# Conditioned transformer block with attention and a bidirectional S5 state-space layer

A Trainium2 kernel in raw Bass, and a series of changes to it. Each change is traced through the code, then its result is given.

The PE runs 36 weight stages of eight units each. The sync engine streams weight chunks into the four slots of `raw`, and the scalar and vector engines split each chunk into high and low parts. Beside 16 of these stages, conditioning weights stream through the two slots of `araw`, and the PE sums them in PSUM bank 4 with `ada_chunk`. The Pool engine prepares 16 S5 quarters, loading `par`, copying powers into `pw` and building `bbf`, `bbb` and the two ends of `ce`, from which the vector engine and the PE make the tables. All order between engines comes from semaphores: loads add 16, compute instructions add 1, and each slot's refill waits for a count that marks its contents as used.

## The inputs

The reference program's inputs, by name, type and shape:

~~~text
x_prompt: float32 [1, 128, 2048]
x_sample: float32 [1, 128, 2048]
cache_l0_k: float32 [1, 128, 16, 128]
cache_l0_v: float32 [1, 128, 16, 128]
state_l1_s5: float32 [1, 2, 2, 128, 64]
c: float32 [1, 2048]
c_ctx: float32 [2048]
l0_norm_g: float32 [2048]
l0_w_ada: float32 [2048, 6144]
l0_b_ada: float32 [6144]
l0_w_in: float32 [2048, 8192]
l0_rpb: float32 [16, 15, 31]
l0_w_out: float32 [2048, 2048]
l1_norm_g: float32 [2048]
l1_w_ada: float32 [2048, 6144]
l1_b_ada: float32 [6144]
l1_w_in: float32 [2048, 4096]
l1_a_re: float32 [2, 128, 64]
l1_a_im: float32 [2, 128, 64]
l1_log_dt: float32 [2, 128]
l1_b_re: float32 [2, 128, 64, 16]
l1_b_im: float32 [2, 128, 64, 16]
l1_c_re: float32 [2, 128, 16, 64]
l1_c_im: float32 [2, 128, 16, 64]
l1_d: float32 [2048]
l1_w_glu: float32 [2048, 2048]
l1_b_glu: float32 [2048]
l1_w_out: float32 [2048, 2048]
final_norm_g: float32 [2048]
~~~

## The kernel

This version passes the check below. Parts that the changes do not touch are left out, as marked.

~~~python
import math
from contextlib import ExitStack
import concourse.bass as bass
from concourse import mybir
import numpy as np
F32 = mybir.dt.float32
F32R = mybir.dt.float32r
ALU = mybir.AluOpType
ACT = mybir.ActivationFunctionType
AX = mybir.AxisListType.X
P = 128
D = 2048
KT = D // P
NS = 2
BN = 512
CK = 4
NCK = KT // CK
NH = 16
HB = BN // P
EPS = 1e-6
QSCALE = float(P) ** -0.5
GRID_W, NA_COLS, NA_ROWS = 64, 16, 8
NEG = -1e30
S5G, S5P, S5C = 128, 64, 16
CH = 4
NCH = P // CH
M2 = NS * NCH
NW = 4
NR = 16
GW = 2 * NR
NDL = 2 * CH - 1
NQ = 4 * NW
GQ = 2 * NR // 4
B_IN0, B_OUT0, B_IN1, B_GLU, B_OUT1, B_END = 0, 16, 20, 28, 32, 36
A_EARLY = 8
UB = 2 * NCK
NU = B_END * UB
AHEAD = 3
TG = KT // 2
STAGES = (B_IN0, B_OUT0, B_IN1, B_GLU, B_OUT1)
def table_units(n):
    if n < 12:
        steps = ((1, 3, 4, 7, 8), (11, 14, 15, 17, 18), (18, 21, 22, 27, 28))[n % 3] if n else (4, 6, 7, 9, 10)
        return tuple(UB * 4 * (n // 3) + u for u in steps)
    steps = ((2, 5, 6, 8, 9), (9, 11, 12, 14, 15), (16, 18, 19, 21, 22), (23, 25, 26, 28, 29))[n - 12]
    return tuple(UB * B_OUT0 + u for u in steps)
ROUND = 1.5 * 2.0 ** 23
TWO_PI_HI = 6.28125
TWO_PI_LO = 2 * math.pi - TWO_PI_HI
def ada_beside(b):
    if 0 <= b < 12:
        return 8 + b
    if B_OUT0 <= b < B_OUT0 + 4:
        return 20 + b - B_OUT0
    return None
S5_BESIDE = (("u", 0, UB * 22 + 1, 2), ("S", 0, UB * 22 + 3, 9), ("u", 1, UB * 23 + 4, 2), ("S", 1, UB * 23 + 6, 9),
             ("u", 2, UB * 25 + 2, 2))
SCAN_FROM = (UB * 23 + 4, UB * 24 + 7)
SCAN_LAG = 20
def s5_beside(k):
    return next(((step, w, k - first) for step, w, first, n in S5_BESIDE if first <= k < first + n), (None, 0, 0))
def is_gate(a):
    return a % 12 >= 8
def fins(b):
    return sum(1 + is_gate(ada_beside(x)) for x in range(b) if ada_beside(x) is not None)
def fin_bank(b):
    return 4 if b == B_IN1 else 7
def ada_order(b):
    return sum(ada_beside(x) is not None for x in range(b))
def build(nc, d):
    with ExitStack() as ctx:
        K = 1024
        def at(name, shape, off, dt=F32):
            return nc.alloc_sbuf_tensor_at(name, shape, dt, offset=16512 + off)
        def sem(name):
            return ctx.enter_context(nc.semaphore(name))
# ... lines 77 to 82 left out
        X = at("X", [P, NS, D], 112 * K)
        gate = at("gate", [P, NS, D], 128 * K)
        WA = at("WA", [P, NS, D], 144 * K)
# ... lines 86 to 122 left out
        bands = at("bands", [P, 4, 2, NDL, S5C], ar + 27 * K + 256)
        pw = at("pw", [P, 2, 2, CH, GQ], ar + 30 * K + 768)
        dm = at("dm", [P, 4, 2, S5C], ar + 31 * K + 256)
        tmp = at("tmp", [P, 18, S5G], 128 * K)
        btab2 = at("btab2", [P, NR, 2, P], 48 * K)
        btab3 = at("btab3", [P, NR, 2, P], 0)
        bth = at("bth", [P, 2, NR // 2, 2, P], 64 * K)
        ctab0 = at("ctab0", [P, 4, 2, CH, GQ, S5C], 32 * K)
        ctab1 = at("ctab1", [P, 4, 2, CH, GQ, S5C], 48 * K)
        kd = at("kd", [P, 2, NR, P], 16 * K)
        hy = at("hy", [P, 2, 2, 2 * GW, NCH], 80 * K)
# ... lines 134 to 147 left out
        Y = at("Y", [P, NS, D], 112 * K)
# ... lines 149 to 151 left out
        ps = ctx.enter_context(nc.psum_tensor("ps", [P, 8, BN], F32))
        band_d = nc.dram_tensor("band_scratch", (NW, 4, 4, 2, S5C, NDL * S5C), F32).ap()
        bt_d = nc.dram_tensor("btab_scratch", (NW, P, NR * 2 * P), F32).ap()
        ct_d = nc.dram_tensor("ctab_scratch", (NW, P, 4, 2 * CH * GQ * S5C), F32).ap()
        u_d = nc.dram_tensor("u_scratch", (NS * P, D), F32).ap()
        x_keep = nc.dram_tensor("x_keep", (P, NS * D), F32).ap()
        gate_keep = nc.dram_tensor("gate_keep", (P, NS * D), F32).ap()
        y_d = nc.dram_tensor("y_scratch", (NS * P, D), F32).ap()
        s_const, s_pole, s_par, s_x = sem("const_in"), sem("poles_in"), sem("params_in"), sem("x_in")
        s_raw = [sem(f"raw_in{i}") for i in range(4)]
        s_araw = [sem(f"araw_in{i}") for i in range(2)]
        s_hi, s_lo, s_wused = sem("w_hi"), sem("w_lo"), sem("w_used")
        s_ada0, s_ada1 = sem("ada_early_used"), sem("ada_used")
        s_cz, s_cond, s_adasb = sem("cond_zero"), sem("cond_ready"), sem("ada_sb")
        s_adaE, s_adaEout = sem("ada_early_fin"), sem("ada_early_out")
        s_adafin, s_adaout, s_bg = sem("ada_fin"), sem("ada_out"), sem("bgate_in")
        s_evA, s_evV = sem("acc_evacuated_act"), sem("acc_evacuated_dve")
        s_tp, s_taff, s_xhi, s_xlo = sem("t_pe"), sem("t_affine"), sem("x_hi"), sem("x_lo")
        s_dve, s_pool = sem("dve_order"), sem("pool_order")
        s_ang, s_exp, s_pow, s_pw = sem("s5_angles"), sem("s5_exp"), sem("s5_powers"), sem("quarter_powers")
        s_btm, s_btT, s_bs = sem("b_table"), sem("b_tr"), sem("b_staged")
        s_bsout = [sem(f"b_stored{i}") for i in range(2)]
        s_ctm, s_ends, s_bbm = sem("c_table"), sem("c_ends"), sem("bb_ready")
        s_ctout, s_dm, s_f = sem("c_stored"), sem("skip_in"), sem("s5_factors")
        s_band, s_bandsb, s_bandd, s_bandout = sem("band_pe"), sem("band_sb"), sem("band_d"), sem("band_stored")
# ... lines 177 to 199 left out
        def utf(w):
            return (utf01, utf23)[w // 2][:, w % 2]
        def wait_evacuated(eng, b):
            if b < B_OUT0:
                eng.wait_ge(s_evA, NS * (b + 1))
            elif b < B_IN1:
                eng.wait_ge(s_evV, NS * (b - B_OUT0 + 1))
            elif b < B_GLU:
                eng.wait_ge(s_evA, NS * (B_OUT0 + b - B_IN1 + 1))
            else:
                eng.wait_ge(s_evV, NS * (B_IN1 - B_OUT0 + b - B_GLU + 1))
        def chain(eng, s):
            n = [0]
            def mark(ins):
                n[0] += 1
                ins.then_inc(s, 1)
                eng.wait_ge(s, n[0])
            return mark
        @block.sync
        def _(sp):
            for name, dst in (("condT", condT), ("ident", ident), ("perm", perm), ("selbc", selbc),
                              ("sel2", sel2), ("bT", bT), ("gT", gT)):
                sp.dma_start(dst[:], d[name]).then_inc(s_const, 16)
            for e in range(A_EARLY * NCK):
                if e >= 4:
                    sp.wait_ge(s_ada0, e - 3)
                sp.dma_start(raw[:, e % 4], d["wada"][e // NCK, :, e % NCK]).then_inc(s_raw[e % 4], 16)
            def half_b_table(n):
                if n == 0:
                    for half in range(2):
                        sp.wait_ge(s_bsout[half], 16 * NQ)
                    sp.wait_ge(s_ctout, 16 * NQ)
                    sp.wait_ge(s_bandout, 128 * NW)
                    sp.wait_ge(s_ada1, NCK * ada_order(B_END))
                if n >= 2:
                    sp.wait_ge(s_S, NR // 2 * (n - 1))
                half = NR // 2 * 2 * P
                sp.dma_start(bth[:, n % 2].rearrange("p r i c -> p (r i c)"),
                             bt_d[n // 2, :, n % 2 * half:(n % 2 + 1) * half]).then_inc(s_bth[n % 2], 16)
                if n == 3:
                    sp.dma_start(btab2[:].rearrange("p r i c -> p (r i c)"), bt_d[2]).then_inc(s_bt[0], 16)
            def load_tables():
                def y_tables(w):
                    sp.dma_start((ctab0, ctab1)[w % 2][:].rearrange("p q i t g c -> p q (i t g c)"), ct_d[w]).then_inc(s_ct[w % 2], 16)
                    for e in range(2):
                        for s in range(CH):
                            p0 = e * CH * S5C + s * S5C
                            k0 = (CH - 1 - s) * S5C
                            sp.dma_start(kd[p0:p0 + S5C, w % 2, :, e * 64:e * 64 + 64],
                                         band_d[w, :, :, e].rearrange("q j c k -> c (q j) k")[:, :, k0:k0 + 64]).then_inc(s_kd[w % 2], 16)
                sp.wait_ge(s_wused, UB * B_GLU - 4)
                sp.dma_start(btab3[:].rearrange("p r i c -> p (r i c)"), bt_d[3]).then_inc(s_bt[1], 16)
                sp.wait_ge(s_kdz, 1)
                for w in range(NW):
                    if w == 1:
                        sp.wait_ge(s_S, NR * NW)
                    if w >= 2:
                        sp.wait_ge(s_y, 4 * (w - 1))
                    y_tables(w)
            for g in range(B_END * NCK):
                b, c = g // NCK, g % NCK
                if g in (84, 85, 98, 100):
                    half_b_table((84, 85, 98, 100).index(g))
                if g == B_GLU * NCK:
                    load_tables()
                    sp.wait_ge(s_S, NR * NW)
                if g == B_GLU * NCK + 2:
                    sp.wait_ge(s_y, 4 * NW)
                if g < 4:
                    sp.wait_ge(s_ada0, A_EARLY * NCK - 3 + g)
                else:
                    sp.wait_ge(s_wused, 2 * (g - 3))
                sp.dma_start(raw[:, g % 4], d["w"][b, :, c]).then_inc(s_raw[g % 4], 16)
                b, c = (g - 3) // NCK, (g - 3) % NCK
                if ada_beside(b) is not None:
                    n = NCK * ada_order(b) + c
                    if n >= 2:
                        sp.wait_ge(s_ada1, n - 1)
                    sp.dma_start(araw[:, n % 2], d["wada"][ada_beside(b), :, c]).then_inc(s_araw[n % 2], 16)
            for c in range(NCK):
                sp.wait_ge(s_fin, c + 1)
                cols = slice(c * BN, (c + 1) * BN)
                sp.dma_start(d["y"][:, :, cols].rearrange("s p c -> p s c"), X[:, :, cols]).then_inc(s_out, 16)
            sp.wait_ge(s_out, 64)
        @block.gpsimd
        def _(pool):
            seq = chain(pool, s_pool)
            for name, dst in (("ldt", tmp[:, 0]), ("are", tmp[:, 1]), ("aim", tmp[:, 2])):
                pool.dma_start(dst, d[name]).then_inc(s_pole, 16)
            for st in range(NS):
                pool.dma_start(WA[:, st], d["x"][st]).then_inc(s_x, 16)
            pool.dma_start(dm[:], d["dm"][0]).then_inc(s_dm, 16)
            seq(nc.gpsimd.memset(bbf[:], 0.0))
            seq(nc.gpsimd.memset(bbb[:], 0.0))
            def quarter(n):
                fwd, bwd = slice(0, S5P), slice(S5P, P)
                w, gs = n // 4, slice(n * GQ, (n + 1) * GQ)
                if n >= 1:
                    pool.wait_ge(s_ctm, 2 * n)
                    pool.wait_ge(s_ends, n)
                pool.dma_start(par[:], d["par"][n]).then_inc(s_par, 16)
                pool.wait_ge(s_pow, 1)
                a = apw[:, :, :, gs]
                seq(nc.gpsimd.tensor_copy(pw[fwd, 0], a[fwd][:, :, ::-1][:, :, 1:CH + 1]))
                seq(nc.gpsimd.tensor_copy(pw[bwd, 0], a[bwd][:, :, 0:CH]))
                seq(nc.gpsimd.tensor_copy(pw[fwd, 1], a[fwd][:, :, 1:CH + 1]))
                nc.gpsimd.tensor_copy(pw[bwd, 1], a[bwd][:, :, ::-1][:, :, 0:CH]).then_inc(s_pw, 1)
                pool.wait_ge(s_pw, n + 1)
                if n >= 1 and n % 4 == 0:
                    store_bands(w - 1)
                    pool.dma_start(dm[:], d["dm"][w]).then_inc(s_dm, 16)
                pool.wait_ge(s_bbm, n + 1)
                if n >= 1:
                    pool.wait_ge(s_band, n)
                    pool.wait_ge(s_ctout, 16 * n)
                seq(nc.gpsimd.tensor_copy(bbf[fwd], bb[fwd]))
                seq(nc.gpsimd.tensor_copy(bbb[bwd], bb[bwd]))
                for j in (0, CH + 1):
                    seq(nc.gpsimd.tensor_copy(ce[:, 0, j], par[:, 2]))
                    last = nc.gpsimd.tensor_scalar(ce[:, 1, j], par[:, 3], -1.0, None, ALU.mult)
                    if j == 0:
                        seq(last)
                last.then_inc(s_ends, 1)
                pool.wait_ge(s_ends, n + 1)
                pool.wait_ge(s_ctm, 2 * (n + 1))
                pool.dma_start(ct_d[w, :, n % 4].rearrange("p (i x) -> p i x", i=2),
                               ce[:, :, 1:CH + 1].rearrange("p i t g c -> p i (t g c)")).then_inc(s_ctout, 16)
            def store_bands(w):
                pool.wait_ge(s_bandd, 4 * (w + 1))
                for j in range(4):
                    for e in range(2):
                        p0 = 32 * j + 16 * e
                        pool.dma_start(band_d[w, :, j, e].rearrange("q c k -> c q k"),
                                       bands[p0:p0 + 16, :, e].rearrange("p q k c -> p q (k c)")).then_inc(s_bandout, 16)
            def gate_bias(i):
                pool.dma_start(bgate[:], d["bgate"][i].partition_broadcast(P)).then_inc(s_bg, 16)
            gate_bias(0)
            for hb in range(NH // HB):
                if hb >= 1:
                    pool.wait_ge(s_pv, hb)
                for name, dst in (("bias", bias_b), ("kcT", kc_b), ("vc", vc_b)):
                    pool.dma_start(dst[:], d[name][hb]).then_inc(s_attin, 16)
                if hb == 1:
                    pool.wait_ge(s_adaout, 6)
                    gate_bias(3)
                if hb == 2:
                    pool.wait_ge(s_adaout, 8)
                    gate_bias(4)
                quarter(3 * hb)
                quarter(3 * hb + 1)
                pool.wait_ge(s_evA, NS * (4 * hb + 2))
                pool.dma_start(d["new_k"][:, hb * BN:(hb + 1) * BN], qkvz[:, 1, 0]).then_inc(s_kvout, 16)
                if hb == 0:
                    pool.wait_ge(s_adaout, 2)
                    gate_bias(1)
                quarter(3 * hb + 2)
                pool.wait_ge(s_evA, NS * (4 * hb + 3))
                pool.dma_start(d["new_v"][:, hb * BN:(hb + 1) * BN], qkvz[:, 2, 0]).then_inc(s_kvout, 16)
                if hb == 0:
                    pool.wait_ge(s_adaout, 4)
                    gate_bias(2)
            pool.wait_ge(s_og, 8)
            pool.wait_ge(s_kvout, 16 * 8)
            for st in range(NS):
                pool.dma_start(X[:, st], d["x"][st]).then_inc(s_x2in, 16)
            quarter(12)
            for i in range(1, 4):
                quarter(12 + i)
                pool.wait_ge(s_adaout, 16 + 2 * i)
                gate_bias(4 + i)
            store_bands(NW - 1)
            for half in range(2):
                pool.wait_ge(s_bsout[half], 16 * NQ)
            for w in range(NW):
                for src, dst, ri, sign in ((0, 0, 0, 1.0), (0, 1, 1, 1.0), (1, 0, 1, -1.0), (1, 1, 0, 1.0)):
                    o = coef[:, w, src, dst].rearrange("p (x s) -> p x s", s=NS)
                    power = apw[:, ri, CH, w * GW:(w + 1) * GW].unsqueeze(2).to_broadcast([P, GW, NS])
                    last = nc.gpsimd.tensor_scalar(o, power, sign, None, ALU.mult)
                    if (w, src, dst) != (NW - 1, 1, 1):
                        seq(last)
# ... lines 380 to 386 left out
            pool.dma_start(gate_keep, gate[:].rearrange("p s c -> p (s c)")).then_inc(s_kept, 16)
            seq(nc.gpsimd.memset(utf01[:], 0.0))
            nc.gpsimd.memset(utr[:], 0.0).then_inc(s_zero, 1)
            def store_u(w):
                wait_evacuated(pool, B_IN1 + w)
                for st in range(NS):
                    pool.dma_start(u_d[st * P:(st + 1) * P, w * BN:(w + 1) * BN], ub[:, w % 2, st]).then_inc(s_ubout[w % 2], 16)
                pool.wait_ge(s_ubout[w % 2], 32 * (w // 2 + 1))
            def load_u(w):
# ... lines 396 to 403 left out
                for e in range(2):
                    for t in range(CH):
                        o = u2p[:].rearrange("p v (e t c) -> p v e t c", e=2, t=CH)[:, :, e, t]
                        last = nc.gpsimd.tensor_copy(o, u2[:, t, e].rearrange("p (v c) -> p v c", c=S5C))
                        if (e, t) != (1, CH - 1):
                            seq(last)
                last.then_inc(s_u2p, 1)
                pool.wait_ge(s_u2p, w + 1)
            for w in range(NW):
                store_u(w)
                if w == 3:
                    pool.wait_ge(s_S, 2 * NR)
                    nc.gpsimd.memset(utf23[:], 0.0).then_inc(s_zero, 1)
                    pool.wait_ge(s_zero, 2)
                load_u(w)
            pool.wait_ge(s_wused, UB * B_GLU)
            nc.gpsimd.memset(kd[:], 0.0).then_inc(s_kdz, 1)
            for w in range(NW):
                pool.wait_ge(s_yout[w], 32)
                if w == 0:
                    pool.wait_ge(s_hy, 6)
                    pool.wait_ge(s_hyf, 6)
                cols = slice(w * BN, (w + 1) * BN)
                pool.dma_start(Y[:, :, cols], y_d[:, cols].rearrange("(s p) c -> p s c", s=NS)).then_inc(s_yin[w], 16)
            pool.wait_ge(s_y, 4 * NW)
# ... lines 429 to 443 left out
        def _(pe):
            mm = nc.tensor.matmul
            tr = nc.tensor.transpose
            def ada_chunk(bank, rhs, c):
                for j in range(CK):
                    last = mm(ps[32 * j:32 * j + 32, bank], cT32[:, c * CK + j], rhs[:, j * BN:(j + 1) * BN],
                              start=c == 0, stop=c == NCK - 1)
                return last
            def ada_columns(a, out):
                for i in range(4):
                    last = mm(out[:, 2 * i:2 * i + 2], adasb[:, a % 2, i * P:(i + 1) * P], sel2[:],
                              start=True, stop=True)
                return last
            pe.wait_ge(s_const, 16 * 7)
            pe.wait_ge(s_cond, 1)
            def ada_early(a):
                if a >= 2:
                    pe.wait_ge(s_adasb, a - 1)
                for c in range(NCK):
                    pe.wait_ge(s_raw[c], 16 * (a + 1))
                    last = ada_chunk(4 if a % 2 == 0 else 1, raw[:, c], c)
                    last.then_inc(s_ada0, 1)
            def tables(k):
                for n in range(NQ):
                    units = table_units(n)
                    for half in range(2):
                        if k == units[1] + half:
                            if half == 0:
                                pe.wait_ge(s_btm, 2 * (n + 1))
                                pe.wait_ge(s_xlo, TG * (1 + n // 12))
                                if n >= 3:
                                    pe.wait_ge(s_og, 2 * min(n // 3, 4))
                                if n < 12 and n % 3 == 1:
                                    pe.wait_ge(s_qTsb, 2 * (n // 3 + 1))
                                if n < 12 and n % 3 == 2:
                                    pe.wait_ge(s_kTsb, 2 * (n // 3 + 1))
                                if n >= 1:
                                    pe.wait_ge(s_bandd, n)
                            for r in range(2):
                                for ri in range(2):
                                    c0 = (2 * r + ri) * P
                                    src = bt[:, ri, 4 * half + 2 * r:4 * half + 2 * r + 2].rearrange("p e c -> p (e c)")
                                    last = tr(ps[:, 5 + half, c0:c0 + P], src, ident[:])
                            last.then_inc(s_btT, 1)
                    if k == units[3]:
                        pe.wait_ge(s_ctm, 2 * (n + 1))
                        pe.wait_ge(s_ends, n + 1)
                        pe.wait_ge(s_bs, 2 * n + 1)
                        if n < 12 and n % 3 == 2:
                            pe.wait_ge(s_sub, 3 * (n // 3 + 1))
                        for half in range(2):
                            for ri in range(2):
                                for j in range(4):
                                    lhs = (bbf, bbb)[half][:, ri, 2 * j:2 * j + 2].rearrange("p e c -> p (e c)")
                                    j0 = (0, 2)[half]
                                    rhs = ce[:, ri, j0:j0 + CH].rearrange("p s (j e) c -> p e s j c", e=2)[:, :, :, j]
                                    out = ps[32 * j:32 * j + 32, 5, half * P:(half + 1) * P]
                                    last = mm(out.rearrange("p (e s c) -> p e s c", e=2, c=S5C), lhs, rhs,
                                              start=ri == 0, stop=ri == 1)
                        last.then_inc(s_band, 1)
            for a in range(A_EARLY):
                ada_early(a)
                pe.wait_ge(s_adasb, a + 1)
                last = ada_columns(a, ps[:, 0, 8 * a:8 * a + 8])
            last.then_inc(s_adaE, 1)
# ... lines 509 to 523 left out
            def unit(b, u):
                k0 = UB * b + u
                if b in STAGES:
                    pe.wait_ge(s_xlo, TG * STAGES.index(b) + u + 1)
                if u == 0 and b >= 2:
                    wait_evacuated(pe, b - 2)
                pe.wait_ge(s_lo, k0 + 1)
# ... lines 531 to 539 left out
            def q_or_k(src, dst_bank, s):
                for st in range(NS):
                    for h in range(HB):
                        last = tr(ps[:, dst_bank + st, h * P:(h + 1) * P], src[:, st, h * P:(h + 1) * P], ident[:])
                last.then_inc(s, 1)
            def attention(hb, b, u):
# ... lines 546 to 559 left out
                if (j, u) == (2, 7):
# ... lines 561 to 564 left out
                    for h in range(HB):
                        c = slice(h * P, (h + 1) * P)
                        mm(ps[:, 5, c], qT[:, 0, c], kT[:, 0, c], start=True, stop=True)
                        mm(ps[:, 6, c], qT[:, 1, c], kT[:, 1, c], start=True, stop=True)
                        last = mm(ps[:, 7, c], qT[:, 1, c], kc_b[:, c], start=True, stop=True)
                    last.then_inc(s_sc, 1)
                if (j, u) == (3, 6):
                    pe.wait_ge(s_prob, 3 * (hb + 1))
                    pe.wait_ge(s_bandd, 3 * hb + 3)
                    pe.wait_ge(s_adaout, fins(b))
                    for i in range(3):
                        for h in range(HB):
                            c = slice(h * P, (h + 1) * P)
                            last = tr(ps[:, 5 + i, c], pr[:, i, c], ident[:])
                    last.then_inc(s_pT, 1)
                if (j, u) == (3, 7):
                    wait_evacuated(pe, 4 * hb + 2)
                    pe.wait_ge(s_pTsb, 3 * (hb + 1))
                    for h in range(HB):
                        c = slice(h * P, (h + 1) * P)
                        mm(ps[:, 5, c], pT[:, 0, c], qkvz[:, 2, 0, c], start=True, stop=True)
                        mm(ps[:, 6, c], pT[:, 1, c], qkvz[:, 2, 1, c], start=True, stop=False)
                        last = mm(ps[:, 6, c], pT[:, 2, c], vc_b[:, c], start=False, stop=True)
                    last.then_inc(s_pv, 1)
            def modulation(b, u):
                a0 = ada_beside(b - 1)
                a1 = ada_beside(b)
                if a0 is not None and u == 2:
                    pe.wait_ge(s_adasb, A_EARLY + ada_order(b))
                    if fins(b - 1) > 0:
                        pe.wait_ge(s_adaout, fins(b - 1))
                    if b % 4 == 3 and b < B_OUT0:
                        pe.wait_ge(s_sub, 3 * (b // 4 + 1))
                    elif 4 <= b < B_OUT0:
                        pe.wait_ge(s_pTsb, 3 * (b // 4))
                    if is_gate(a0):
                        last = mm(ps[:, fin_bank(b)], selbc[:, 0], adasb[:, a0 % 2], start=True, stop=True)
                    else:
                        last = ada_columns(a0, ps[:, fin_bank(b)])
                    last.then_inc(s_adafin, 1)
                if a0 is not None and u == 4 and is_gate(a0):
                    pe.wait_ge(s_adaout, fins(b - 1) + 1)
                    mm(ps[:, fin_bank(b)], selbc[:, 1], adasb[:, a0 % 2], start=True, stop=True).then_inc(s_adafin, 1)
                if a1 is not None and u % 2 == 1:
                    c = u // 2
                    if c == 0:
                        pe.wait_ge(s_adasb, A_EARLY + ada_order(b))
                    n = NCK * ada_order(b) + c
                    pe.wait_ge(s_araw[n % 2], 16 * (n // 2 + 1))
                    ada_chunk(4, araw[:, n % 2], c).then_inc(s_ada1, 1)
            def s5_transposed(w, i):
                n = 4 * w + i
                if i == 0:
                    pe.wait_ge(s_u2p, w + 1)
                    if w >= 1:
                        pe.wait_ge(s_STsb, 8 * w)
                if n >= 2:
                    pe.wait_ge(s_uTsb, 2 * (n - 1))
                for v in range(4):
                    src = u2p[:, 4 * (i // 2) + v]
                    out = ps[:, 5 + n % 2, v * P:(v + 1) * P]
                    if i % 2 == 0:
                        last = tr(out, src, ident[:])
                    else:
                        last = mm(out, src, perm[:], start=True, stop=True)
                last.then_inc(s_uT, 1)
            def s5_sums(w, j):
                if j == 0:
                    pe.wait_ge(s_uTsb, 8 * (w + 1))
                    if w == 0:
                        pe.wait_ge(s_adaout, fins(B_END))
                    if w >= 2:
                        pe.wait_ge(s_bt[w - 2], 16)
                for r in (2 * j, 2 * j + 1) if j < NR // 2 else ():
                    n = NR // 2 * w + j
                    if n >= 2 and r % 2 == 0:
                        pe.wait_ge(s_Ssb, n - 1)
                    if w < 2:
                        h = 2 * w + r // 8
                        if r % 8 == 0:
                            pe.wait_ge(s_bth[h % 2], 16 * (w + 1))
                        table = bth[:, h % 2, r % 8]
                    else:
                        table = (btab2, btab3)[w - 2][:, r]
                    for dr, src in ((0, utf(w)[:, r]), (1, utr[:, r])):
                        out = ps[:, (4, 7)[n % 2], r % 2 * 2 * P:(r % 2 + 1) * 2 * P].rearrange("p (i c) -> p i c", i=2)[
                            :, :, dr * S5P:(dr + 1) * S5P]
                        last = mm(out, src, table[:, :, dr * S5P:(dr + 1) * S5P], start=True, stop=True)
                    last.then_inc(s_S, 1)
                if j >= 1:
# ... lines 655 to 682 left out
            for b in range(B_END):
                if b == B_OUT0:
                    pe.wait_ge(s_og, 8)
                if b == B_IN1:
                    pe.wait_ge(s_bandd, NQ)
                    pe.wait_ge(s_bs, 2 * NQ)
                if b == B_GLU:
                    wait_evacuated(pe, B_GLU - 1)
# ... lines 691 to 710 left out
                for u in range(UB):
                    if b in STAGES and u + AHEAD < TG:
                        transposed(STAGES.index(b), u + AHEAD)
                    unit(b, u)
# ... lines 715 to 725 left out
        def _(act):
# ... lines 727 to 730 left out
            def square_sums(src, c, junk, before):
                for st in range(NS):
                    if before + st > 0:
                        act.wait_ge(s_stat, before + st)
                    af(junk(st), src[:, st, c * BN:(c + 1) * BN], ACT.Square,
                       accum_out=stat[:, 24 + NS * c + st:25 + NS * c + st]).then_inc(s_stat, 1)
            def junk_bank(st):
                return ps[:, 2]
            def junk_wa(st):
                return WA[:, st, 0:BN]
            def scale_rows(i, src, dst):
                act.wait_ge(s_rstd, 2 * i + 1)
                af(stat[:, 8 * i + 4:8 * i + 6], stat[:, 8 * i + 2:8 * i + 4], ACT.Sqrt).then_inc(s_stat, 1)
                act.wait_ge(s_rstd, 2 * i + 2)
                for c in range(NCK):
                    cols = slice(c * BN, (c + 1) * BN)
                    for st in range(NS):
                        last = af(dst[:, st, cols], src[:, st, cols], ACT.Copy, scale=stat[:, 8 * i + 6 + st:8 * i + 7 + st])
                    last.then_inc(s_xn, 1)
# ... lines 750 to 755 left out
            def adasb_early(a):
                act.wait_ge(s_ada0, NCK * (a + 1))
                af(adasb[:, a % 2], ps[:, 4 if a % 2 == 0 else 1], ACT.Copy).then_inc(s_adasb, 1)
            def tables(k):
                for n in range(NQ):
                    units = table_units(n)
                    for half in range(2):
                        if k == units[1] + half:
                            if n >= 1:
                                act.wait_ge(s_bsout[half], 16 * n)
                            act.wait_ge(s_btT, 2 * n + half + 1)
                            af(bs[:, half].rearrange("p x c -> p (x c)"), ps[:, 5 + half], ACT.Copy).then_inc(s_bs, 1)
                            c0 = (n % 4 * 2 + half) * BN
                            act.wait_ge(s_bs, 2 * n + half + 1)
                            act.dma_start(bt_d[n // 4, :, c0:c0 + BN], bs[:, half].rearrange("p x c -> p (x c)")).then_inc(s_bsout[half], 16)
                    if k == units[3]:
                        if n >= 4 and n % 4 == 0:
# ... lines 773 to 787 left out
            def split(k):
                g = k // 2
                act.wait_ge(s_raw[g % 4], 16 * (A_EARLY * NCK // 4 + g // 4 + 1))
                if k >= 4:
                    act.wait_ge(s_wused, k - 3)
                src = raw[:, g % 4, (k % 2) * 2 * BN:(k % 2 + 1) * 2 * BN]
                af(whi[:, k % 4].rearrange("p k c -> p (k c)"), src, ACT.Copy).then_inc(s_hi, 1)
# ... lines 795 to 814 left out
            def evacuate_in0(b):
# ... lines 816 to 827 left out
                for st in range(NS):
                    af(qkvz[:, j, st], ps[:, 2 * (b % 2) + st], ACT.Silu if j == 3 else ACT.Copy).then_inc(s_evA, 1)
            def attention(hb, j, u):
                if (j, u) == (1, 3):
# ... lines 832 to 851 left out
            def s5_transposed(w, i):
                act.wait_ge(s_uT, 4 * w + i + 1)
                if i == 0:
                    act.wait_ge(s_zero, 1 + w // 2)
                if i == 1 and w >= 1:
                    act.wait_ge(s_S, NR * w)
                for e in range(2):
                    h = slice(e * M2, (e + 1) * M2)
                    dst = (utf(w) if i % 2 == 0 else utr)[h]
                    dst = dst.rearrange("p (g v) m -> p v g m", g=2)[:, 4 * (i // 2):4 * (i // 2) + 4, :, h]
                    af(dst, ps[h, 5 + i % 2].rearrange("p (v g m) -> p v g m", v=4, g=2), ACT.Copy).then_inc(s_uTsb, 1)
# ... lines 863 to 880 left out
            def s5_backward(w):
                act.wait_ge(s_scan, w + 1)
                act.wait_ge(s_wused, UB * B_GLU)
                if w >= 2:
                    act.wait_ge(s_y, 4 * (w - 1))
                src = sb[:, w % 2].rearrange("p k i x -> p i x k")
                for ri in range(2):
                    dst = hy[S5P:P, w % 2, ri]
                    af(dst[:, :, NCH - 1], h0[S5P:P, w, ri], ACT.Copy)
                    af(dst[:, :, 0:NCH - 1], src[S5P:P, ri, :, 0:NCH - 1][:, :, ::-1], ACT.Copy).then_inc(s_hy, 1)
            def s5_outputs(w):
                if w >= 2:
# ... lines 893 to 907 left out
            for k in range(-4, NU):
# ... lines 909 to 913 left out
                if k >= 0 and u == 0 and ada_beside(b - 1) is not None:
                    a = ada_beside(b - 1)
                    act.wait_ge(s_ada1, NCK * ada_order(b))
                    if ada_order(b) > 2:
                        act.wait_ge(s_adafin, fins(b - 1))
                    af(adasb[:, a % 2], ps[:, 4], ACT.Copy).then_inc(s_adasb, 1)
                if 0 <= b < B_OUT0:
                    attention(b // 4, b % 4, u)
# ... lines 922 to 984 left out
        def _(dve):
# ... lines 986 to 1000 left out
            def mean_squares(i):
                ss_, ms, root, inv = (stat[:, 8 * i + j:8 * i + j + 2] for j in (0, 2, 4, 6))
                dve.wait_ge(s_stat, 9 * i + 8)
                seq(nc.vector.tensor_reduce(ss_, stat[:, 24:32].rearrange("p (c s) -> p s c", s=NS), AX, ALU.add))
                ts(ms, ss_, 1.0 / D, EPS, ALU.mult, ALU.add).then_inc(s_rstd, 1)
                dve.wait_ge(s_stat, 9 * i + 9)
                nc.vector.reciprocal(inv, root).then_inc(s_rstd, 1)
# ... lines 1008 to 1038 left out
            def b_table(n):
                dve.wait_ge(s_par, 16 * (n + 1))
                dve.wait_ge(s_pw, n + 1)
                if n >= 1:
                    dve.wait_ge(s_ends, n)
                    dve.wait_ge(s_btT, 2 * n)
                bre, bim = par[:, 0], par[:, 1]
# ... lines 1046 to 1051 left out
                seq(tt(m2g, fim, bre, ALU.mult))
                tt(bb[:, 1], bb[:, 1], m2g, ALU.add).then_inc(s_bbm, 1)
                dve.wait_ge(s_bbm, n + 1)
                def times(dst, power, v):
                    return tt(dst.rearrange("p (g t c) -> p g t c", t=CH, c=S5C),
                              power.rearrange("p t g -> p g t").unsqueeze(3).to_broadcast([P, GQ, CH, S5C]),
                              v.unsqueeze(2).to_broadcast([P, GQ, CH, S5C]), ALU.mult)
                for ri in range(2):
                    out = bt[:, ri].rearrange("p g k -> p (g k)")
                    times(out, pw[:, 0, 0], bb[:, ri])
                    seq(times(m2[:], pw[:, 0, 1], bb[:, 1 - ri]))
                    tt(out, out, m2[:], ALU.add if ri else ALU.subtract).then_inc(s_btm, 1)
                    dve.wait_ge(s_btm, 2 * n + ri + 1)
            def c_table(n):
# ... lines 1066 to 1068 left out
                def times(dst, power, v):
                    return tt(dst.rearrange("p (t g c) -> p t g c", t=CH, c=S5C),
                              power.unsqueeze(3).to_broadcast([P, CH, GQ, S5C]),
                              v.unsqueeze(1).to_broadcast([P, CH, GQ, S5C]), ALU.mult)
                for ri in range(2):
# ... lines 1074 to 1078 left out
                    else:
                        last = nc.vector.scalar_tensor_tensor(out, out, -1.0, m2[:], ALU.mult, ALU.subtract)
                    last.then_inc(s_ctm, 1)
                    dve.wait_ge(s_ctm, 2 * n + ri + 1)
            def add_diagonals(n):
                dve.wait_ge(s_bandsb, n + 1)
                dve.wait_ge(s_dm, 16 * (n // 4 + 1))
                diag = bands[:, n % 4, :, CH - 1]
                back = ps[:, 5, P:2 * P].rearrange("p (e k c) -> p e k c", e=2, c=S5C)[:, :, CH - 1]
                seq(tt(diag, diag, back, ALU.add))
                tt(diag, diag, dm[:, n % 4], ALU.add).then_inc(s_bandd, 1)
            def tables(k):
                for n in range(NQ):
                    units = table_units(n)
                    if k == units[0]:
                        b_table(n)
                    if k == units[2]:
                        c_table(n)
                    if k == units[4]:
                        add_diagonals(n)
# ... lines 1099 to 1118 left out
            def split(k):
                g = k // 2
                dve.wait_ge(s_hi, k + 1)
                src = raw[:, g % 4, (k % 2) * 2 * BN:(k % 2 + 1) * 2 * BN]
                tt(wlo[:, g % 4, k % 2].rearrange("p k c -> p (k c)"), src,
                   whi[:, k % 4].rearrange("p k c -> p (k c)").bitcast(F32), ALU.subtract).then_inc(s_lo, 1)
            def modulated(i, g):
                n = TG * i + g
                lay = i // 2
                dve.wait_ge(s_tp, n + 1)
                for k in range(2):
                    for st in range(NS):
                        kt = 2 * g + k
                        x = ps[:, 5 + n % 3, (2 * k + st) * P:(2 * k + st + 1) * P]
                        last = ts(x, x, gsT[:, lay, kt, st:st + 1], shT[:, lay, kt, st:st + 1], ALU.mult, ALU.add)
                last.then_inc(s_taff, 1)
            def low(i, g):
                n = TG * i + g
                dve.wait_ge(s_xhi, n + 1)
                tt(xlo[:, 2 * g:2 * g + 2].rearrange("p k s c -> p (k s c)"), ps[:, 5 + n % 3],
                   xhi[:, 2 * g:2 * g + 2].rearrange("p k s c -> p (k s c)").bitcast(F32), ALU.subtract).then_inc(s_xlo, 1)
            def by_head(x):
                return x.rearrange("p (h c) -> p h c", h=HB)
            def over_keys(x):
                return x.unsqueeze(2).to_broadcast([P, HB, P])
# ... lines 1144 to 1188 left out
            def residual(b, lay, buf):
                c0 = b % 4 * BN
                dve.wait_ge(s_wused, UB * (b + 1))
                for st in range(NS):
                    tt(buf[:, st], ps[:, 2 * (b % 2) + st], gate[:, st, c0:c0 + BN], ALU.mult).then_inc(s_evV, 1)
                wait_evacuated(dve, b)
                for st in range(NS):
                    last = tt(X[:, st, c0:c0 + BN], X[:, st, c0:c0 + BN], buf[:, st], ALU.add)
                last.then_inc(s_x2, 1)
                dve.wait_ge(s_x2, b % 4 + 1 + 4 * lay)
# ... lines 1199 to 1214 left out
            def scanned(w):
                fin = sb[:, w % 2, NCH - 1].rearrange("p i (r e s) -> p i e r s", e=2, s=NS)
                for e in range(2):
                    g0 = w * GW + e * NR
                    last = nc.vector.tensor_copy(fs[:, :, g0:g0 + NR], fin[:, :, e, :, 0])
                last.then_inc(s_scan, 1)
            def s5_forward(w):
                dve.wait_ge(s_scan, w + 1)
                dve.wait_ge(s_wused, UB * B_GLU)
                if w >= 2:
                    dve.wait_ge(s_y, 4 * (w - 1))
                src = sb[:, w % 2].rearrange("p k i x -> p i x k")
                for ri in range(2):
                    dst = hy[0:S5P, w % 2, ri]
                    nc.vector.tensor_copy(dst[:, :, 0], h0[0:S5P, w, ri])
                    nc.vector.tensor_copy(dst[:, :, 1:NCH], src[0:S5P, ri, :, 0:NCH - 1]).then_inc(s_hyf, 1)
            for k in range(-4, NU):
                if k + 4 < NU and not 0 <= k + 4 - UB * B_GLU < 4:
# ... lines 1233 to 1311 left out
_OUTS = {"y": (NS, P, D), "new_k": (P, D), "new_v": (P, D), "new_state": (2, 2, S5G, S5P)}
def _blocks(w):
    n = w.shape[1] // BN
    v = w.reshape(NCK, CK, P, n, BN).transpose(3, 2, 0, 1, 4)
    return v.reshape(n, P, NCK, CK * BN)
def _quarters(a):
    v = a.reshape(P, NW, 2, 4, 4, -1).transpose(0, 1, 3, 4, 2, 5)
    return v.reshape(a.shape)
# ... lines 1320 to 1369 left out
def kernel(**inputs):
# ... lines 1371 to 1374 left out
    d = {name: nc.dram_tensor("in_" + name, a.shape, mybir.dt.from_np(a.dtype), kind="ExternalInput").ap()
         for name, a in arrays.items()}
    for name, shape in _OUTS.items():
        d[name] = nc.dram_tensor("out_" + name, shape, F32, kind="ExternalOutput").ap()
# ... lines 1379 to 1384 left out
~~~

## The check

Each version is built for the chip and then run in the instruction-level simulator with its race detector on. The run must end, and the outputs must be finite and agree with the reference within bounds. A version can fail by a data race (a PSUM bank conflict among them), a semaphore race, a deadlock, NaN or inf, wrong values, a read of memory that it has not written, or a refusal by the build. The simulator fills memory that was never written with NaN and refuses most reads of bytes that still belong to an earlier tile.

## Change 1, to the kernel above

~~~diff
--- before.py
+++ after.py
@@ -605,13 +605,13 @@
                 if a0 is not None and u == 4 and is_gate(a0):
                     pe.wait_ge(s_adaout, fins(b - 1) + 1)
                     mm(ps[:, fin_bank(b)], selbc[:, 1], adasb[:, a0 % 2], start=True, stop=True).then_inc(s_adafin, 1)
-                if a1 is not None and u % 2 == 1:
-                    c = u // 2
-                    if c == 0:
-                        pe.wait_ge(s_adasb, A_EARLY + ada_order(b))
-                    n = NCK * ada_order(b) + c
-                    pe.wait_ge(s_araw[n % 2], 16 * (n // 2 + 1))
-                    ada_chunk(4, araw[:, n % 2], c).then_inc(s_ada1, 1)
+                if a1 is not None and u % 4 == 3:
+                    for c in (u // 2 - 1, u // 2):
+                        if c == 0:
+                            pe.wait_ge(s_adasb, A_EARLY + ada_order(b))
+                        n = NCK * ada_order(b) + c
+                        pe.wait_ge(s_araw[n % 2], 16 * (n // 2 + 1))
+                        ada_chunk(4, araw[:, n % 2], c).then_inc(s_ada1, 1)
             def s5_transposed(w, i):
                 n = 4 * w + i
                 if i == 0:
~~~

The change makes `modulation` issue its `ada_chunk` calls in pairs, at units 3 and 7, instead of one at each odd unit. Two things are to be checked: whether the sync engine's `s_ada1` waits before refilling `araw` can always be met without a circular wait through `raw` and `s_wused`, and whether each pair finds both its chunks in `araw` under the `s_araw` counts awaited.

For stage `b`, the sync engine reaches `araw` chunk `c` at `g = 4b + 3 + c`, after issuing `raw` group `g`. `sp.wait_ge(s_ada1, n - 1)` asks for chunk `n - 2`. For `c` 0 and 1 that chunk is issued at unit 7 of the preceding conditioning stage; for `c` 2 and 3, at unit 3 of stage `b`. Unit 7 of stage `b - 1` uses group `4b - 1` and unit 3 uses `4b + 1`, both issued before the waits concerned. The `s_wused` wait ahead of `c = 1` asks for `8b + 2` units, through unit 1, and the one ahead of `c = 3` for `8b + 6`, through unit 5. Each ends before the pair at unit 3 or 7, so no circle closes.

`(u // 2 - 1, u // 2)` is (0, 1) at unit 3 and (2, 3) at unit 7, so `n` still rises by one. Even `n` uses slot 0 and odd `n` slot 1, each load adding 16, so `16 * (n // 2 + 1)` marks exactly load `n`. `s_ada1` rides on a chunk's last matmul, and matmuls complete in program order, so a slot is refilled only after its read.

Verdict: it passes the check.

Result: the version passed the check.

## Change 2, to the kernel above

~~~diff
--- before.py
+++ after.py
@@ -300,11 +300,10 @@
                 pool.dma_start(par[:], d["par"][n]).then_inc(s_par, 16)
                 pool.wait_ge(s_pow, 1)
                 a = apw[:, :, :, gs]
-                seq(nc.gpsimd.tensor_copy(pw[fwd, 0], a[fwd][:, :, ::-1][:, :, 1:CH + 1]))
-                seq(nc.gpsimd.tensor_copy(pw[bwd, 0], a[bwd][:, :, 0:CH]))
-                seq(nc.gpsimd.tensor_copy(pw[fwd, 1], a[fwd][:, :, 1:CH + 1]))
+                nc.gpsimd.tensor_copy(pw[fwd, 0], a[fwd][:, :, ::-1][:, :, 1:CH + 1])
+                nc.gpsimd.tensor_copy(pw[bwd, 0], a[bwd][:, :, 0:CH])
+                nc.gpsimd.tensor_copy(pw[fwd, 1], a[fwd][:, :, 1:CH + 1])
                 nc.gpsimd.tensor_copy(pw[bwd, 1], a[bwd][:, :, ::-1][:, :, 0:CH]).then_inc(s_pw, 1)
-                pool.wait_ge(s_pw, n + 1)
                 if n >= 1 and n % 4 == 0:
                     store_bands(w - 1)
                     pool.dma_start(dm[:], d["dm"][w]).then_inc(s_dm, 16)
~~~

The change drops the `s_pool` waits between the four copies into `pw` and the pool engine's own wait on `s_pw` after them. Two things are to be checked: whether the `s_pw` increment on the last copy implies that the three earlier copies have landed before `b_table` reads `pw`, and whether the next `quarter` rewrites `pw` only after `c_table` has read it.

The four copies read `apw`, ready behind `s_pow`, and write disjoint parts of `pw`: partitions 0 to 63 or 64 to 127, index 0 or 1. None reads another's output. Each spans 64 partitions, so the cores divide every one alike and no partition meets two cores. The Trainium skill's "GPSIMD Engine Reference" says a core starts the next instruction once its own share is finished, and that completion needs all eight cores. When the fourth copy completes, every core has finished its earlier shares, so `s_pw` at `n + 1` covers all four, and `b_table` awaits it before its first `times`.

The Pool engine's next compute instruction is the copy into `bbf`, behind `pool.wait_ge(s_bbm, n + 1)`. `b_table` raises `s_bbm` only after `dve.wait_ge(s_pw, n + 1)`, which orders that copy too.

For `n >= 1`, `quarter(n)` still opens with `pool.wait_ge(s_ctm, 2 * n)`. `c_table` raises `s_ctm` twice per quarter, on each pass's final vector instruction. A count of `2 * n` therefore closes `c_table(n - 1)`, and `b_table(n - 1)` stands before it on the vector engine. The rewrite of `pw` comes after both.

Verdict: it passes the check.

Result: the version passed the check.

## Change 3, on top of change 1

~~~diff
--- before.py
+++ after.py
@@ -256,6 +256,8 @@
                     if w >= 2:
                         sp.wait_ge(s_y, 4 * (w - 1))
                     y_tables(w)
+            for c in range(2):
+                sp.dma_start(araw[:, c], d["wada"][ada_beside(0), :, c]).then_inc(s_araw[c], 16)
             for g in range(B_END * NCK):
                 b, c = g // NCK, g % NCK
                 if g in (84, 85, 98, 100):
@@ -270,12 +272,13 @@
                 else:
                     sp.wait_ge(s_wused, 2 * (g - 3))
                 sp.dma_start(raw[:, g % 4], d["w"][b, :, c]).then_inc(s_raw[g % 4], 16)
-                b, c = (g - 3) // NCK, (g - 3) % NCK
-                if ada_beside(b) is not None:
-                    n = NCK * ada_order(b) + c
-                    if n >= 2:
-                        sp.wait_ge(s_ada1, n - 1)
-                    sp.dma_start(araw[:, n % 2], d["wada"][ada_beside(b), :, c]).then_inc(s_araw[n % 2], 16)
+                b, half = (g // NCK - 1, 1) if g % NCK == 1 else (g // NCK, 0)
+                if g % 2 == 1 and (b, half) > (0, 0) and ada_beside(b) is not None:
+                    for c in (2 * half, 2 * half + 1):
+                        n = NCK * ada_order(b) + c
+                        if n >= 2:
+                            sp.wait_ge(s_ada1, n - 1)
+                        sp.dma_start(araw[:, n % 2], d["wada"][ada_beside(b), :, c]).then_inc(s_araw[n % 2], 16)
             for c in range(NCK):
                 sp.wait_ge(s_fin, c + 1)
                 cols = slice(c * BN, (c + 1) * BN)
@@ -291,20 +294,19 @@
             pool.dma_start(dm[:], d["dm"][0]).then_inc(s_dm, 16)
             seq(nc.gpsimd.memset(bbf[:], 0.0))
             seq(nc.gpsimd.memset(bbb[:], 0.0))
-            def quarter(n):
-                fwd, bwd = slice(0, S5P), slice(S5P, P)
-                w, gs = n // 4, slice(n * GQ, (n + 1) * GQ)
-                if n >= 1:
-                    pool.wait_ge(s_ctm, 2 * n)
-                    pool.wait_ge(s_ends, n)
+            fwd, bwd = slice(0, S5P), slice(S5P, P)
+            def quarter_inputs(n):
                 pool.dma_start(par[:], d["par"][n]).then_inc(s_par, 16)
                 pool.wait_ge(s_pow, 1)
+                gs = slice(n * GQ, (n + 1) * GQ)
                 a = apw[:, :, :, gs]
                 seq(nc.gpsimd.tensor_copy(pw[fwd, 0], a[fwd][:, :, ::-1][:, :, 1:CH + 1]))
                 seq(nc.gpsimd.tensor_copy(pw[bwd, 0], a[bwd][:, :, 0:CH]))
                 seq(nc.gpsimd.tensor_copy(pw[fwd, 1], a[fwd][:, :, 1:CH + 1]))
                 nc.gpsimd.tensor_copy(pw[bwd, 1], a[bwd][:, :, ::-1][:, :, 0:CH]).then_inc(s_pw, 1)
                 pool.wait_ge(s_pw, n + 1)
+            def quarter(n):
+                w = n // 4
                 if n >= 1 and n % 4 == 0:
                     store_bands(w - 1)
                     pool.dma_start(dm[:], d["dm"][w]).then_inc(s_dm, 16)
@@ -324,6 +326,8 @@
                 pool.wait_ge(s_ctm, 2 * (n + 1))
                 pool.dma_start(ct_d[w, :, n % 4].rearrange("p (i x) -> p i x", i=2),
                                ce[:, :, 1:CH + 1].rearrange("p i t g c -> p i (t g c)")).then_inc(s_ctout, 16)
+                if n + 1 < NQ:
+                    quarter_inputs(n + 1)
             def store_bands(w):
                 pool.wait_ge(s_bandd, 4 * (w + 1))
                 for j in range(4):
@@ -334,6 +338,7 @@
             def gate_bias(i):
                 pool.dma_start(bgate[:], d["bgate"][i].partition_broadcast(P)).then_inc(s_bg, 16)
             gate_bias(0)
+            quarter_inputs(0)
             for hb in range(NH // HB):
                 if hb >= 1:
                     pool.wait_ge(s_pv, hb)
~~~

The change loads `araw` in pairs, the first ahead of the main loop, and moves each quarter's `par` load and `pw` copies into `quarter_inputs`, called one quarter ahead. Two things are to be checked: whether the `araw` loads match `ada_chunk` in order and count through `s_araw` and `s_ada1` without deadlock, and whether `quarter_inputs(n + 1)` overwrites `par` and `pw` only after quarter `n`'s last reads.

Ahead of the loop, chunks 0 and 1 of stage 0 fill both slots. Inside it, `(b, half) > (0, 0)` skips `g = 1` and `g = 3`; `g = 5` loads `n` 2 and 3, `g = 7` loads 4 and 5. Each chunk is loaded once, in order, so `16 * (n // 2 + 1)` names its load. Half 0 of stage `b`, at `g = 4b + 3`, awaits counts raised by unit 7 of the preceding conditioning stage; half 1, at `4b + 5`, awaits unit 3's. With stage `b - 1` as the preceding one, those units use `raw` groups `4b - 1` and `4b + 1`, already issued, so nothing circles. `n - 1` counts chunk `n - 2`, the slot's previous content.

`par` is read by the vector engine's tables and by the Pool copies into `ce`; `pw` is read by the vector engine's tables. Before `quarter_inputs(n + 1)`, `quarter(n)` awaits `s_ends` at `n + 1`, closing the `ce` copies, and `s_ctm` at `2 * (n + 1)`, closing `c_table(n)` and the `b_table(n)` ahead of it. `quarter_inputs(0)` has no earlier readers; the loads of `bias_b`, `kc_b` and `vc_b` now queue behind its `s_pow`, but the PE already needs that count at `k = 6`, through `s_btm` and `s_pw`, before it reads `kc_b` at `k = 23`. `s_par` and `s_pw` still rise once per quarter, in order.

Verdict: it passes the check.

Result: the version passed the check.

## Change 4, on top of change 1

~~~diff
--- before.py
+++ after.py
@@ -291,20 +291,19 @@
             pool.dma_start(dm[:], d["dm"][0]).then_inc(s_dm, 16)
             seq(nc.gpsimd.memset(bbf[:], 0.0))
             seq(nc.gpsimd.memset(bbb[:], 0.0))
-            def quarter(n):
-                fwd, bwd = slice(0, S5P), slice(S5P, P)
-                w, gs = n // 4, slice(n * GQ, (n + 1) * GQ)
-                if n >= 1:
-                    pool.wait_ge(s_ctm, 2 * n)
-                    pool.wait_ge(s_ends, n)
+            fwd, bwd = slice(0, S5P), slice(S5P, P)
+            def quarter_inputs(n):
                 pool.dma_start(par[:], d["par"][n]).then_inc(s_par, 16)
                 pool.wait_ge(s_pow, 1)
+                gs = slice(n * GQ, (n + 1) * GQ)
                 a = apw[:, :, :, gs]
                 seq(nc.gpsimd.tensor_copy(pw[fwd, 0], a[fwd][:, :, ::-1][:, :, 1:CH + 1]))
                 seq(nc.gpsimd.tensor_copy(pw[bwd, 0], a[bwd][:, :, 0:CH]))
                 seq(nc.gpsimd.tensor_copy(pw[fwd, 1], a[fwd][:, :, 1:CH + 1]))
                 nc.gpsimd.tensor_copy(pw[bwd, 1], a[bwd][:, :, ::-1][:, :, 0:CH]).then_inc(s_pw, 1)
                 pool.wait_ge(s_pw, n + 1)
+            def quarter(n):
+                w = n // 4
                 if n >= 1 and n % 4 == 0:
                     store_bands(w - 1)
                     pool.dma_start(dm[:], d["dm"][w]).then_inc(s_dm, 16)
@@ -324,6 +323,8 @@
                 pool.wait_ge(s_ctm, 2 * (n + 1))
                 pool.dma_start(ct_d[w, :, n % 4].rearrange("p (i x) -> p i x", i=2),
                                ce[:, :, 1:CH + 1].rearrange("p i t g c -> p i (t g c)")).then_inc(s_ctout, 16)
+                if n + 1 < NQ:
+                    quarter_inputs(n + 1)
             def store_bands(w):
                 pool.wait_ge(s_bandd, 4 * (w + 1))
                 for j in range(4):
@@ -334,6 +335,7 @@
             def gate_bias(i):
                 pool.dma_start(bgate[:], d["bgate"][i].partition_broadcast(P)).then_inc(s_bg, 16)
             gate_bias(0)
+            quarter_inputs(0)
             for hb in range(NH // HB):
                 if hb >= 1:
                     pool.wait_ge(s_pv, hb)
~~~

The change moves each quarter's `par` load and `pw` copies into `quarter_inputs`, called at the end of the preceding quarter and once before the first. Two things are to be checked: whether the waits ending `quarter(n)` cover every read of `par` and `pw` before `quarter_inputs(n + 1)` overwrites them, and whether `s_pow` is reached without the `bias_b`, `kc_b` and `vc_b` loads now queued behind it.

`quarter(n)` ends by awaiting `s_ends` at `n + 1` and `s_ctm` at `2 * (n + 1)`. The first rides on the last Pool instruction that reads `par[:, 3]`; the copies from `par[:, 2]` are held by `seq`. The second is raised by both passes of `c_table(n)`, which the vector engine runs after `b_table(n)`, the reader of `par[:, 0]`, `par[:, 1]` and `pw[:, 0]`. `quarter_inputs(n + 1)` follows these waits, and they have the values that opened `quarter(n + 1)` in the version it starts from. `s_par` and `s_pw` still rise once per quarter, in order.

The pole loads into `tmp` are issued first on the Pool queue, ahead of `quarter_inputs(0)`. The printed reads of the delayed loads are the PE's: `kc_b` at (2, 7), `k = 23`, and `vc_b` at (3, 7), `k = 31`. At `k = 6` the PE already awaits `s_btm` at 2, from `b_table(0)`, which awaits `s_pw` at 1, raised behind `s_pow`. Those readers stand after `s_pow`, so it does not hang on them. Once it is counted, the four copies finish and the three loads are issued.

Verdict: it passes the check.

Result: the version passed the check.
